# A change to a kernel

A Trainium2 kernel in Tile for eight cores. Each change is traced through the code before it is run; then its result is given, and at the end why.

## The inputs

From the reference program:

~~~python
D_MODEL = 1024
BATCH = 1
SEQ = 2048
DEPTH = 1
CHUNK = 64
LRU_WIDTH = 512
LRU_HEADS = 8
LRU_HEAD_DIM = LRU_WIDTH // LRU_HEADS
LRU_CONV_WIDTH = 4
LRU_C = 8.0
GMLP_WIDTH = 512
GMLP_GROUPS = 4
GMLP_GROUP_DIM = GMLP_WIDTH // GMLP_GROUPS
GMLP_BLOCK = 128
MIX_WIDTH = LRU_WIDTH + GMLP_WIDTH
IN_COLS = 2 * LRU_WIDTH + 2 * GMLP_WIDTH
D_FF = 3 * D_MODEL
FFN_CONV_WIDTH = 3
N_MOD = 6
EPS = 1e-6
kernel_name = "hybrid_rglru_gmlp_convffn_block"
_first_inputs = setup_float32
_narrow_inputs = setup_float32
~~~

The reference program's inputs, by name, type and shape, before any split over the cores:

~~~text
x: bfloat16 [1, 2048, 1024]
c: bfloat16 [1, 1024]
w_ada: bfloat16 [1, 1024, 6144]
b_ada: bfloat16 [1, 6144]
g_mix_pre: bfloat16 [1, 1024]
g_mix_post: bfloat16 [1, 1024]
w_in: bfloat16 [1, 1024, 2048]
conv_w: bfloat16 [1, 4, 512]
conv_b: bfloat16 [1, 512]
w_rgate: bfloat16 [1, 8, 64, 64]
b_rgate: bfloat16 [1, 8, 64]
w_igate: bfloat16 [1, 8, 64, 64]
b_igate: bfloat16 [1, 8, 64]
lru_a: bfloat16 [1, 512]
v_norm_g: bfloat16 [1, 512]
v_norm_b: bfloat16 [1, 512]
w_spatial: bfloat16 [1, 4, 128, 128]
b_spatial: bfloat16 [1, 4, 128]
g_lru_out: bfloat16 [1, 512]
g_gmlp_out: bfloat16 [1, 512]
w_out: bfloat16 [1, 1024, 1024]
g_ffn_pre: bfloat16 [1, 1024]
g_ffn_post: bfloat16 [1, 1024]
w_up: bfloat16 [1, 1024, 6144]
ffn_conv_w: bfloat16 [1, 3, 6144]
ffn_conv_b: bfloat16 [1, 6144]
w_down: bfloat16 [1, 3072, 1024]
~~~

## The kernel

This version passes the check below.

~~~python
import contextlib
from concourse import bass, mybir
from concourse.libnrt import (
    TRN2_NUM_CORES_PER_NODE,
    PhysicalAddress,
    get_dma_mask_from_physical,
    logical_to_physical_core_id,
)
from concourse.masks import make_identity
AF = mybir.ActivationFunctionType
OP = mybir.AluOpType
F32 = mybir.dt.float32
BF = mybir.dt.bfloat16
AX = mybir.AxisListType
ET = mybir.EngineType
EPS = 1e-6
ALL8 = ("core_a", "core_b", "hbm")
EARLY = 8
def input_shard_spec():
    return {"c": (None, ALL8), "w_ada": (None, ALL8, None)}
def kernel(tc, ins, outs):
    nc = tc.nc
    ins = {k: v[:] for k, v in ins.items()}
    out = outs[0][:][0]
    x = ins["x"][0]
    groups = [list(range(8))]
    w_in, w_out, w_up, w_down = (ins[k][0] for k in ("w_in", "w_out", "w_up", "w_down"))
    w_ada = ins["w_ada"][0]
    sync_dep = mybir.DependencyInfo(mybir.DependencyClass.Sync, mybir.DependencyReason.DATA)
    with (
        tc.sbuf_pool(name="const", bufs=1) as cp,
        tc.sbuf_pool(name="ring", bufs=8) as wp,
        tc.sbuf_pool(name="work", bufs=2) as tp,
        tc.psum_pool(name="ps", bufs=8) as pp,
        contextlib.ExitStack() as stack,
        tc.manual_schedule(engines={ET.PE, ET.Activation, ET.DVE, ET.Pool, ET.SP}),
    ):
        mp = stack.enter_context(tc.sbuf_pool(name="mid", bufs=1))
        def ps(shape=(128, 512), dt=F32):
            return pp.tile(list(shape), dt, tag="ps", name="ps")
        def rows(ap):
            return ap.flatten().rearrange("(r p) -> r p", p=128)
        V, A, P, T = nc.vector, nc.scalar, nc.gpsimd, nc.tensor
        flight = []
        def stream(dst, src, after=None):
            d = nc.sync.dma_start(out=dst, in_=src)
            if len(flight) >= 3:
                tc.add_manual_dep(d.ins, flight[-3], sync_dep, reason="bounded queue")
            if after is not None:
                tc.add_manual_dep(d.ins, after, sync_dep, reason="after a send")
            flight.append(d.ins.name)
        def kmaj(w, c0, after=None, nm="wk"):
            t = wp.tile([128, 8, 512], BF, tag="w", name=nm)
            src = w[:, c0 : c0 + 512].rearrange("(k p) c -> p k c", p=128)
            stream(t[:, 0:4, :], src[:, 0:4, :])
            stream(t[:, 4:8, :], src[:, 4:8, :], after)
            return t
        def rmaj(w, r0, after=None, nm="wr"):
            t = wp.tile([128, 4, 1024], BF, tag="w", name=nm)
            src = w[r0 : r0 + 512, :].rearrange("(k p) c -> p k c", p=128)
            stream(t[:, 0:2, :], src[:, 0:2, :])
            stream(t[:, 2:4, :], src[:, 2:4, :], after)
            return t
        ones = cp.tile([128, 512], BF, name="ones")
        V.memset(ones[:], 1.0)
        xb = cp.tile([128, 2, 1024], BF, name="xb")
        xh = mp.tile([4, 1024], BF, name="xh")
        spid = nc.sync.partition_id()
        for dst, row, n in ((xb[:, 1, :], spid * 256 + 128, 128), (xh[:], (spid * 256 + 2044) % 2048, 4),
                            (xb[:, 0, :], spid * 256, 128)):
            nc.sync.dma_start(out=dst, in_=x[bass.ds(row, n), :])
        c_t = cp.tile([128, 1], BF, name="c_t")
        A.dma_start(out=c_t[:], in_=ins["c"].rearrange("a p -> p a"))
        ada01 = mp.tile([128, 2048], BF, tag="m4a", name="ada01")
        A.dma_start(out=ada01[:, 0:1024], in_=w_ada[:, 0:1024])
        A.dma_start(out=ada01[:, 1024:2048], in_=w_ada[:, 1024:2048])
        la = cp.tile([128, 4], BF, name="la")
        A.dma_start(out=la[:], in_=ins["lru_a"][0].rearrange("(b p) -> p b", p=128))
        dum = cp.tile([128, 1], F32, name="dum")
        A.activation(dum[:], ones[:, 0:1], AF.Tanh)
        def rowset(names, eng, nm):
            n = sum(k for _, k in names)
            t = mp.tile([n, 128], BF, name=nm)
            off, pos = {}, 0
            for name, k in names:
                eng.dma_start(out=t[pos : pos + k, :], in_=rows(ins[name]))
                off[name] = pos
                pos += k
            return t, off
        pE, offE = rowset(
            [("b_ada", 48), ("g_mix_pre", 8), ("conv_w", 16), ("conv_b", 4), ("b_rgate", 4), ("b_igate", 4)], P, "pE"
        )
        parts, everys = [], []
        for i, n in enumerate((16, 8, 24)):
            parts.append(cp.tile([128, n], F32, name=f"part{i}"))
            everys.append(cp.tile([128, 8, n], F32, name=f"every{i}"))
        class Gather:
            def __init__(self, dst, name):
                self.dst = dst
                self.ctx = tc.collective(replica_groups=groups, shared_outs=[dst], sems=1, stream=name)
                self.cc = self.ctx.__enter__()
            def send(self, src):
                cc = self.cc
                (recv,) = cc.sems
                inc = cc.remote_dma_broadcast_einops(self.dst, src, remote_sem=recv, repeat="R p f -> S p R f")
                cc.wait_inc(recv, inc, acquire=[self.dst])
                self.ctx.__exit__(None, None, None)
        x_mod0 = Gather(everys[0][:], "mod0")
        ident = cp.tile([128, 128], BF, name="ident")
        make_identity(nc, ident[:])
        mhalf = cp.tile([128, 2], F32, name="mhalf")
        V.memset(mhalf[:], -0.5)
        mrow = cp.tile([128, 8], F32, name="mrow")
        V.memset(mrow[:], 1.0)
        V.memset(mrow[:, 0:1], 0.0)
        cA = cp.tile([128, 4, 9], F32, name="cA")
        cH = cp.tile([128, 4, 9], F32, name="cH")
        V.memset(cA[:], 0.0)
        V.memset(cH[:], 0.0)
        hall = cp.tile([128, 9, 16], BF, name="hall")
        V.memset(hall[:, 0, :], 0.0)
        wg = []
        for nm in ("w_rgate", "w_igate"):
            t = cp.tile([128, 4, 128], BF, name="bd_" + nm)
            V.memset(t[:], 0.0)
            wg.append(t)
        zeros = mp.tile([128, 256], F32, name="zeros")
        V.memset(zeros[:], 0.0)
        vpid = V.partition_id()
        mask = cp.tile([128, 1], F32, name="mask")
        V.tensor_copy(out=mask[:], in_=mrow[:, bass.ds(vpid, 1)])
        def tiny(nm, n=1, p=128, bufs=2):
            return tp.tile([p, n], F32, tag=nm, name=nm, bufs=bufs)
        def pw(dst, src):
            n = src.shape[-1]
            P.tensor_tensor(out=dst, in0=src, in1=mhalf[: src.shape[0], 0:n], op=OP.pow)
        def keep_busy(n):
            pw_ = ps()
            for _ in range(n):
                T.matmul(pw_[:], lhsT=ones[:, 0:128], rhs=ones[:], start=True, stop=True)
        keep_busy(5)
        cth = cp.tile([128, 1], F32, name="cth")
        A.activation(cth[:], c_t[:], AF.Tanh, scale=0.5)
        chalf = cp.tile([128, 1], F32, name="chalf")
        V.tensor_scalar(out=chalf[:], in0=c_t[:], scalar1=0.5, scalar2=None, op0=OP.mult)
        cact = cp.tile([128, 1], BF, name="cact")
        V.scalar_tensor_tensor(out=cact[:], in0=cth[:], scalar=1.0, in1=chalf[:], op0=OP.add, op1=OP.mult)
        def mod_mm(pm, src, b0, b1):
            for b in range(b0, b1):
                T.matmul(pm[:, b : b + 1], lhsT=src[:, b * 128 : (b + 1) * 128], rhs=cact[:], start=True, stop=True)
        pm0 = ps((128, 16))
        mod_mm(pm0, ada01, 0, 8)
        keep_busy(3)
        mod_mm(pm0, ada01, 8, 16)
        ab = cp.tile([128, 4], F32, name="ab")
        e = cp.tile([128, 4], F32, name="e")
        d = cp.tile([128, 4], F32, name="d")
        s = cp.tile([128, 4], F32, name="s")
        s2 = cp.tile([128, 4], F32, name="s2")
        acc = cp.tile([128, 4], F32, name="acc")
        relu = cp.tile([128, 4], F32, name="relu")
        sp = cp.tile([128, 4], F32, name="sp")
        sp2 = cp.tile([128, 4], F32, name="sp2")
        spm4 = cp.tile([128, 4], F32, name="spm4")
        def softplus():
            yield V.tensor_scalar(out=d[:], in0=e[:], scalar1=2.0, scalar2=None, op0=OP.add)
            yield V.reciprocal(out=d[:], in_=d[:])
            yield V.tensor_tensor(out=s[:], in0=e[:], in1=d[:], op=OP.mult)
            yield V.tensor_tensor(out=s2[:], in0=s[:], in1=s[:], op=OP.mult)
            yield V.tensor_scalar(out=acc[:], in0=s2[:], scalar1=1.0 / 15, scalar2=None, op0=OP.mult)
            for kk in (13, 11, 9, 7, 5, 3):
                yield V.scalar_tensor_tensor(
                    out=acc[:], in0=acc[:], scalar=1.0 / kk, in1=s2[:], op0=OP.add, op1=OP.mult
                )
            yield V.tensor_scalar(
                out=relu[:], in0=la[:], scalar1=-1.0, scalar2=0.0, op0=OP.mult, op1=OP.max
            )
            yield V.scalar_tensor_tensor(out=acc[:], in0=acc[:], scalar=1.0, in1=s[:], op0=OP.add, op1=OP.mult)
            yield V.scalar_tensor_tensor(
                out=sp[:], in0=acc[:], scalar=2.0, in1=relu[:], op0=OP.mult, op1=OP.add
            )
            yield V.tensor_scalar(out=sp2[:], in0=sp[:], scalar1=2.0, scalar2=None, op0=OP.mult)
            yield V.tensor_scalar(out=spm4[:], in0=sp[:], scalar1=-4.0, scalar2=None, op0=OP.mult)
        soft = softplus()
        def step(n):
            for _ in range(n):
                next(soft, None)
        xn = mp.tile([128, 2, 1024], BF, tag="m4b", name="xn")
        scr = tp.tile([128, 1024], BF, tag="scq", name="scq")
        xhs = mp.tile([4, 1024], BF, name="xhs")
        sah, sch, rh = tiny("sah"), tiny("sch"), tiny("rh")
        sums = {t: (tiny("sa"), tiny("sb"), tiny("sc"), tiny("r")) for t in (1, 0)}
        rx = {}
        def stat_a(t):
            sa, sb, sc, r = sums[t]
            A.activation(scr[:, 0:512], xb[:, t, 0:512], AF.Square, accum_out=sa[:])
            V.scalar_tensor_tensor(
                out=scr[:, 512:1024], in0=xb[:, t, 512:1024], scalar=1.0, in1=xb[:, t, 512:1024],
                op0=OP.mult, op1=OP.mult, accum_out=sb[:],
            )
        def stat_b(t):
            sa, sb, sc, r = sums[t]
            V.tensor_scalar(out=sc[:], in0=sb[:], scalar1=sa[:], scalar2=1024 * EPS, op0=OP.add, op1=OP.add)
            pw(r[:], sc[:])
            rx[t] = r
        def xnorm(t):
            V.tensor_scalar(
                out=xn[:, t, :], in0=xb[:, t, :], scalar1=rx[t][:], scalar2=32.0, op0=OP.mult, op1=OP.mult
            )
        stat_a(1)
        A.activation(xhs[:], xh[:], AF.Square, accum_out=sah[0:4])
        stat_b(1)
        p0_copy = V.tensor_copy(out=parts[0][:], in_=pm0[:, 0:16]).ins.name
        x_mod0.send(parts[0][:])
        x_mod1 = Gather(everys[1][:], "mod1")
        stat_a(0)
        A.activation(ab[:], la[:], AF.Abs)
        A.activation(e[:], ab[:], AF.Exp, scale=-1.0)
        V.tensor_scalar(out=sch[0:4], in0=sah[0:4], scalar1=1024 * EPS, scalar2=None, op0=OP.add)
        pw(rh[0:4], sch[0:4])
        xnorm(1)
        stat_b(0)
        step(1)
        V.tensor_scalar(out=xhs[:], in0=xh[:], scalar1=rh[0:4], scalar2=32.0, op0=OP.mult, op1=OP.mult)
        step(1)
        xnorm(0)
        cE = cp.tile([128, 84], F32, name="cE")
        ptE = ps((128, 84), BF)
        banks = [ps((128, 3, 260), BF) for _ in range(3)]
        def bank(k, lo, hi):
            return banks[k // 3][:, k % 3, lo:hi]
        def transp(t):
            for k in range(8):
                T.transpose(bank(k, 4 + t * 128, 132 + t * 128), xn[:, t, k * 128 : (k + 1) * 128], ident[:])
        transp(1)
        T.transpose(ptE[:], pE[:], ident[0:84, 0:84])
        A.copy(cE[:], ptE[:])
        for k in range(8):
            T.transpose(bank(k, 0, 4), xhs[:, k * 128 : (k + 1) * 128], ident[0:4, 0:4])
        sh1 = cp.tile([128, 16], F32, name="sh1")
        V.tensor_reduce(out=sh1[:], in_=everys[0][:].rearrange("p r f -> p f r"), axis=AX.X, op=OP.add)
        def colE(name, i=0, n=1):
            return cE[:, offE[name] + i : offE[name] + i + n]
        transp(0)
        keep_busy(1)
        dconv = mp.tile([128, 4, 4, 128], BF, name="dconv")
        def diag(b, eng):
            for k in range(4):
                w = colE("conv_w", 4 * k + b)
                if eng is V:
                    step(1)
                    V.tensor_scalar(out=dconv[:, b, k, :], in0=ident[:], scalar1=w, scalar2=None, op0=OP.mult)
                else:
                    A.activation(dconv[:, b, k, :], ident[:], AF.Copy, scale=w)
        S1 = cp.tile([128, 8], F32, name="S1")
        V.tensor_tensor(out=sh1[:], in0=sh1[:], in1=colE("b_ada", 0, 16), op=OP.add)
        V.scalar_tensor_tensor(
            out=S1[:], in0=sh1[:, 8:16], scalar=1.0, in1=colE("g_mix_pre", 0, 8), op0=OP.add, op1=OP.mult
        )
        hT = mp.tile([128, 8, 288], BF, name="hT")
        def modulate(eng, dst, src, k, S, sh):
            if eng is V:
                V.tensor_scalar(
                    out=dst, in0=src, scalar1=S[:, k : k + 1], scalar2=sh[:, k : k + 1], op0=OP.mult, op1=OP.add
                )
            else:
                A.activation(dst, src, AF.Identity, scale=S[:, k : k + 1], bias=sh[:, k : k + 1])
        KORD = (0, 3, 1, 2, 4, 5, 6, 7)
        for k in KORD:
            modulate(A if k // 3 == 1 else V, hT[:, k, 28:288], bank(k, 0, 260), k, S1, sh1)
            step(1)
        diag(0, V)
        diag(1, A)
        diag(2, A)
        win = {}
        t = wp.tile([128, 8, 512], BF, tag="w", name="win0")
        src0 = w_in[:, 0:512].rearrange("(k p) c -> p k c", p=128)
        stream(t[:, 0:4, :], src0[:, 0:4, :])
        stream(t[:, 4:6, :], src0[:, 4:6, :], p0_copy)
        stream(t[:, 6:8, :], src0[:, 6:8, :])
        win[0] = t
        for i, nm in enumerate(("w_rgate", "w_igate")):
            wv = ins[nm][0].rearrange("(b two) i j -> two i b j", two=2)
            for h in range(2):
                nc.sync.dma_start(out=wg[i][h * 64 : h * 64 + 64, :, h * 64 : h * 64 + 64], in_=wv[h])
        ada2 = mp.tile([128, 1024], BF, name="ada2")
        stream(ada2[:], w_ada[:, 2048:3072])
        win[3] = kmaj(w_in, 1536, None, "win3")
        win[2] = kmaj(w_in, 1024, None, "win2")
        win[1] = kmaj(w_in, 512, None, "win1")
        wout = {}
        wout[0] = rmaj(w_out, 0, None, "wout0")
        wsp = mp.tile([128, 4, 128], BF, name="wsp")
        P.dma_start(out=wsp[:], in_=ins["w_spatial"][0].rearrange("g i j -> i g j"))
        vnb = mp.tile([128, 512], BF, name="vnb")
        P.dma_start(out=vnb[:], in_=ins["v_norm_b"].broadcast_to([128, 512]))
        bsp = mp.tile([1, 512], BF, name="bsp")
        P.dma_start(out=bsp[:], in_=ins["b_spatial"].rearrange("a g i -> a (g i)"))
        pL, offL = rowset(
            [("g_mix_post", 8), ("g_ffn_pre", 8), ("g_ffn_post", 8), ("g_lru_out", 4), ("g_gmlp_out", 4),
             ("v_norm_g", 4)], P, "pL",
        )
        pb = mp.tile([96, 128], BF, name="pb")
        pc = mp.tile([96, 128], BF, name="pc")
        fcw = rows(ins["ffn_conv_w"])
        P.dma_start(out=pb[:], in_=fcw[0:96, :])
        P.dma_start(out=pc[0:48, :], in_=fcw[96:144, :])
        P.dma_start(out=pc[48:96, :], in_=rows(ins["ffn_conv_b"]))
        av = mp.tile([128, 4, 256], F32, name="av")
        qv = mp.tile([128, 4, 256], F32, name="qv")
        hl = mp.tile([128, 4, 256], F32, name="hl")
        Ac = mp.tile([128, 4, 256], F32, name="Ac")
        carry = cp.tile([128, 2, 4], F32, name="carry")
        pz, zbs, pxs, xcbs, pgs, tis = {}, {}, {}, {}, {}, {}
        def z_mm(b, lo=0, hi=8):
            if lo == 0:
                pz[b] = ps((128, 259))
            for k in KORD[lo:hi]:
                T.matmul(
                    pz[b][:], lhsT=win[0][:, k, b * 128 : (b + 1) * 128], rhs=hT[:, k, 29:288],
                    start=(k == 0), stop=(k == 7),
                )
        def z_out(b):
            zbs[b] = tp.tile([128, 259], BF, tag="zb", name="zb", bufs=3)
            V.tensor_copy(out=zbs[b][:, 3:259], in_=pz[b][:, 3:259])
            V.tensor_scalar(out=zbs[b][:, 0:3], in0=pz[b][:, 0:3], scalar1=mask[:], scalar2=None, op0=OP.mult)
        def conv_mm(b):
            pxs[b] = ps((128, 256))
            for k in range(4):
                T.matmul(
                    pxs[b][:], lhsT=dconv[:, b, k, :], rhs=zbs[b][:, k : k + 256], start=(k == 0), stop=(k == 3)
                )
        def conv_out(b):
            xcbs[b] = tp.tile([128, 256], BF, tag="xcb", name="xcb", bufs=4)
            V.tensor_scalar(out=xcbs[b][:], in0=pxs[b][:], scalar1=colE("conv_b", b), scalar2=None, op0=OP.add)
        def gates_mm(b):
            pgs[b] = ps((128, 2, 256))
            for i in range(2):
                row = offE[("b_rgate", "b_igate")[i]] + b
                T.matmul(
                    pgs[b][:, i, :], lhsT=pE[:], rhs=ident[0:84, row : row + 1].broadcast_to([84, 256]),
                    start=True, stop=False,
                )
                T.matmul(pgs[b][:, i, :], lhsT=wg[i][:, b, :], rhs=xcbs[b][:], start=False, stop=True)
        def gate_act(b):
            tri = tp.tile([128, 2, 256], F32, tag="tri", name="tri")
            A.activation(tri[:], pgs[b][:], AF.Tanh, scale=0.5)
            A.activation(av[:, b, :], tri[:, 0, :], AF.Exp, scale=spm4[:, b : b + 1], bias=spm4[:, b : b + 1])
            A.activation(qv[:, b, :], tri[:, 0, :], AF.Tanh, scale=sp2[:, b : b + 1], bias=sp2[:, b : b + 1])
            tis[b] = tri
        def gate_in(b):
            ti = tis[b][:, 1, :]
            if b < 3:
                P.tensor_tensor(out=ti, in0=ti, in1=xcbs[b][:], op=OP.mult)
                P.tensor_tensor(out=hl[:, b, :], in0=ti, in1=xcbs[b][:], op=OP.add)
            else:
                V.scalar_tensor_tensor(out=hl[:, b, :], in0=ti, scalar=1.0, in1=xcbs[b][:], op0=OP.add, op1=OP.mult)
        def gate_vec(b):
            V.scalar_tensor_tensor(
                out=hl[:, b, :], in0=av[:, b, :], scalar=1.0, in1=hl[:, b, :], op0=OP.add, op1=OP.mult
            )
        def decay_scan(b):
            V.tensor_tensor_scan(
                out=Ac[:, b, :], data0=av[:, b, :], data1=zeros[:], initial=1.0, op0=OP.mult, op1=OP.add
            )
        uT = mp.tile([128, 2, 4, 128], BF, name="uT")
        gT = mp.tile([128, 2, 4, 128], BF, name="gT")
        vn = mp.tile([128, 2, 512], BF, name="vn")
        pv, pu, pg = {}, {}, {}
        def v_mm(t, k0=0, k1=8):
            if k0 == 0:
                pv[t] = ps()
            for k in range(k0, k1):
                T.matmul(
                    pv[t][:], lhsT=hT[:, k, 32 + t * 128 : 160 + t * 128], rhs=win[3][:, k, :],
                    start=(k == 0), stop=(k == 7),
                )
        def c_mm(dst, t, w):
            dst[t] = ps((128, 4, 128))
            for b in range(4):
                for k in range(8):
                    T.matmul(
                        dst[t][:, b, :], lhsT=w[:, k, b * 128 : (b + 1) * 128],
                        rhs=hT[:, k, 32 + t * 128 : 160 + t * 128], start=(k == 0), stop=(k == 7),
                    )
        def colL(name, i=0, n=1):
            return cL[:, offL[name] + i : offL[name] + i + n]
        wsT = mp.tile([128, 4, 128], BF, name="wsT")
        Tb = mp.tile([128, 4, 128], F32, name="Tb")
        cL = cp.tile([128, 36], F32, name="cL")
        fcol = cp.tile([128, 192], F32, name="fcol")
        call = cp.tile([128, 8, 8], F32, name="call")
        gcs = {}
        def mod_cols(i, b0, n, name):
            m = cp.tile([128, n], F32, name=name)
            V.tensor_reduce(out=m[:], in_=everys[i][:].rearrange("p r f -> p f r"), axis=AX.X, op=OP.add)
            V.tensor_tensor(out=m[:], in0=m[:], in1=colE("b_ada", b0, n), op=OP.add)
            return m
        def gate_cols(nm, m):
            gcs[nm] = cp.tile([128, 8], BF, name="gc" + nm)
            V.scalar_tensor_tensor(
                out=gcs[nm][:], in0=m, scalar=32.0, in1=colL(nm, 0, 8), op0=OP.mult, op1=OP.mult
            )
        def gate_rows(nm, G):
            for half in range(2):
                pG = ps()
                for k in range(4):
                    kk = half * 4 + k
                    T.matmul(
                        pG[:, k * 128 : (k + 1) * 128], lhsT=gcs[nm][:, kk : kk + 1].broadcast_to([128, 128]),
                        rhs=ident[:], start=True, stop=True,
                    )
                A.copy(G[:, half * 512 : (half + 1) * 512], pG[:])
        z_mm(0, 0, 4)
        z_mm(1, 0, 4)
        z_mm(0, 4, 8)
        z_mm(1, 4, 8)
        z_out(0)
        step(20)
        z_mm(2, 0, 4)
        conv_mm(0)
        z_out(1)
        conv_out(0)
        z_mm(2, 4, 8)
        gates_mm(0)
        conv_mm(1)
        gate_act(0)
        diag(3, V)
        conv_out(1)
        z_mm(3, 0, 4)
        gates_mm(1)
        z_out(2)
        gate_act(1)
        conv_mm(2)
        z_mm(3, 4, 8)
        conv_out(2)
        z_out(3)
        gates_mm(2)
        gate_act(2)
        conv_mm(3)
        gate_in(0)
        decay_scan(0)
        conv_out(3)
        gate_in(1)
        pm1 = ps((128, 8))
        gates_mm(3)
        gate_act(3)
        gate_in(2)
        mod_mm(pm1, ada2, 0, 8)
        ptL = ps((128, 36), BF)
        T.transpose(ptL[:], pL[:], ident[0:36, 0:36])
        pt = ps((128, 192), BF)
        T.transpose(pt[:, 0:96], pb[:], ident[0:96, 0:96])
        T.transpose(pt[:, 96:192], pc[:], ident[0:96, 0:96])
        ptW = ps((128, 4, 128), BF)
        for g in range(4):
            T.transpose(ptW[:, g, :], wsp[:, g, :], ident[:])
        gate_vec(0)
        decay_scan(1)
        V.tensor_copy(out=parts[1][:], in_=pm1[:, 0:8])
        x_mod1.send(parts[1][:])
        x_carry = Gather(call[:], "carry")
        v_mm(1)
        gate_vec(1)
        decay_scan(2)
        gate_vec(2)
        gate_in(3)
        decay_scan(3)
        gate_vec(3)
        V.tensor_copy(out=carry[:, 0, :], in_=Ac[:, :, 255])
        V.tensor_copy(out=wsT[:], in_=ptW[:])
        P.memset(wsT[64:128, :, 0:64], 0.0)
        V.tensor_copy(out=cL[:], in_=ptL[:])
        for b in range(0, 4, 2):
            A.activation(qv[:, b : b + 2, :], qv[:, b : b + 2, :], AF.Sqrt, scale=0.25)
        A.copy(fcol[:], pt[:])
        c_mm(pu, 1, win[2])
        def bx(b):
            (P if b > 1 else V).tensor_tensor(out=hl[:, b, :], in0=hl[:, b, :], in1=qv[:, b, :], op=OP.mult)
        def state_scan(b):
            V.tensor_tensor_scan(
                out=hl[:, b, :], data0=av[:, b, :], data1=hl[:, b, :], initial=0.0, op0=OP.mult, op1=OP.add
            )
        md1 = mod_cols(1, 16, 8, "md1")
        gate_cols("g_mix_post", md1[:])
        bx(2)
        bx(3)
        bx(0)
        bx(1)
        for b in range(4):
            state_scan(b)
        h_copy = V.tensor_copy(out=carry[:, 1, :], in_=hl[:, :, 255]).ins.name
        c_mm(pg, 1, win[1])
        pT = ps((128, 4, 128))
        for g in range(4):
            T.matmul(pT[:, g, :], lhsT=vnb[:, g * 128 : (g + 1) * 128], rhs=wsT[:, g, :], start=True, stop=False)
            T.matmul(pT[:, g, :], lhsT=ones[0:1, 0:128], rhs=bsp[:, g * 128 : (g + 1) * 128], start=False, stop=True)
        v_mm(0)
        c_mm(pu, 0, win[2])
        gv, mv, rvs = {}, {}, {}
        def v_stats(t):
            gv[t] = tp.tile([128, 512], F32, tag="gv", name="gv")
            A.activation(gv[t][:], pv[t][:], AF.Gelu_apprx_tanh)
            st = tp.tile([128, 6], F32, tag="st", name="st")
            V.bn_stats(out=st[:], in_=gv[t][:])
            mv[t] = tp.tile([128, 2], F32, tag="mv", name="mv")
            V.bn_aggr(out=mv[t][:], in_=st[:])
            ve = tiny("ve")
            V.tensor_scalar(out=ve[:], in0=mv[t][:, 1:2], scalar1=EPS, scalar2=None, op0=OP.add)
            rvs[t] = tiny("rv")
            pw(rvs[t][:], ve[:])
        def v_norm(t):
            V.tensor_scalar(
                out=vn[:, t, :], in0=gv[t][:], scalar1=mv[t][:, 0:1], scalar2=rvs[t][:], op0=OP.subtract, op1=OP.mult
            )
        yb = mp.tile([128, 8, 2, 128], BF, tag="m4b", name="yb")
        ysq = mp.tile([128, 8, 2, 128], BF, tag="m4a", name="ysq")
        hin = cp.tile([128, 4], F32, name="hin")
        sms = {}
        def gmlp_mm(t):
            sms[t] = ps((128, 4, 128))
            for g in range(4):
                T.matmul(
                    sms[t][:, g, :], lhsT=vn[:, t, g * 128 : (g + 1) * 128], rhs=wsT[:, g, :], start=True, stop=True
                )
        def gmlp(t):
            sm = tp.tile([128, 4, 128], BF, tag="h", name="sm")
            for g in range(4):
                V.scalar_tensor_tensor(
                    out=sm[:, g, :], in0=sms[t][:, g, :], scalar=colL("v_norm_g", g), in1=Tb[:, g, :],
                    op0=OP.mult, op1=OP.add,
                )
            yield
            V.tensor_tensor(out=yb[:, 4:8, t, :], in0=sm[:], in1=uT[:, t], op=OP.mult)
            A.activation(ysq[:, 4:8, t, :], yb[:, 4:8, t, :], AF.Square)
            yield
        def lru_out(t):
            h = tp.tile([128, 4, 128], BF, tag="h", name="h")
            for b in range(4):
                V.scalar_tensor_tensor(
                    out=h[:, b, :], in0=Ac[:, b, t * 128 : t * 128 + 128], scalar=hin[:, b : b + 1],
                    in1=hl[:, b, t * 128 : t * 128 + 128], op0=OP.mult, op1=OP.add,
                )
            yield
            V.tensor_tensor(out=yb[:, 0:4, t, :], in0=h[:], in1=gT[:, t], op=OP.mult)
            A.activation(ysq[:, 0:4, t, :], yb[:, 0:4, t, :], AF.Square)
            yield
        x_carry.send(carry[:].rearrange("p a b -> p (a b)"))
        x_mod2 = Gather(everys[2][:], "mod2")
        wout[1] = wp.tile([128, 4, 1024], BF, tag="w", name="wout1")
        src1 = w_out[512:1024, :].rearrange("(k p) c -> p k c", p=128)
        stream(wout[1][:, 0:2, :], src1[:, 0:2, :], h_copy)
        stream(wout[1][:, 2:4, :], src1[:, 2:4, :])
        ada35 = wp.tile([128, 3072], BF, tag="w", name="ada35")
        stream(ada35[:], w_ada[:, 3072:6144])
        wup = {}
        for j in range(6):
            for q in range(2):
                wup[j, q] = kmaj(w_up, q * 3072 + j * 512, None, "wup")
        wdn = [rmaj(w_down, j * 512, None, "wdn") for j in range(6)]
        def row_scale(eng, part, b):
            g = colL(("g_lru_out", "g_gmlp_out")[part], b)
            if eng is V:
                V.tensor_scalar(out=wout[part][:, b, :], in0=wout[part][:, b, :], scalar1=g, scalar2=None, op0=OP.mult)
            else:
                A.activation(wout[part][:, b, :], wout[part][:, b, :], AF.Copy, scale=g)
        v_stats(1)
        row_scale(A, 0, 0)
        A.activation(gT[:, 1], pg[1][:], AF.Gelu_apprx_tanh)
        A.activation(uT[:, 1], pu[1][:], AF.Gelu_apprx_tanh)
        A.copy(Tb[:], pT[:])
        G1 = cp.tile([128, 1024], BF, name="G1")
        gate_rows("g_mix_post", G1)
        row_scale(A, 0, 1)
        row_scale(A, 0, 2)
        cS = cp.tile([128, 4, 9], F32, name="cS")
        V.tensor_copy(out=cA[:, :, 1:9], in_=call[:, :, 0:4].rearrange("p r b -> p b r"))
        V.tensor_copy(out=cH[:, :, 1:9], in_=call[:, :, 4:8].rearrange("p r b -> p b r"))
        def fl(t):
            return t[:].rearrange("p b r -> p (b r)")
        V.tensor_tensor_scan(out=fl(cS), data0=fl(cA), data1=fl(cH), initial=0.0, op0=OP.mult, op1=OP.add)
        V.tensor_copy(out=hin[:].unsqueeze(2), in_=cS[:, :, bass.ds(vpid, 1)])
        list(lru_out(1))
        v_norm(1)
        gmlp_mm(1)
        row_scale(V, 0, 3)
        row_scale(V, 1, 0)
        row_scale(V, 1, 1)
        list(gmlp(1))
        row_scale(V, 1, 2)
        row_scale(V, 1, 3)
        v_stats(0)
        A.activation(uT[:, 0], pu[0][:], AF.Gelu_apprx_tanh)
        x2 = cp.tile([128, 2, 1024], F32, name="x2")
        xn2 = cp.tile([128, 2, 1024], BF, name="xn2")
        h2T = cp.tile([128, 8, 288], BF, name="h2T")
        wo = {}
        def wo_mm(t, part):
            if t not in wo:
                wo[t] = (ps((128, 2)), {})
            pss, banks_ = wo[t]
            for half in range(2):
                p_ = ps()
                for b in range(4):
                    T.matmul(
                        p_[:], lhsT=yb[:, part * 4 + b, t, :],
                        rhs=wout[part][:, b, half * 512 : half * 512 + 512], start=(b == 0), stop=(b == 3),
                    )
                banks_[part, half] = p_
                if half == 0:
                    for b in range(4):
                        T.matmul(
                            pss[:, part : part + 1], lhsT=ysq[:, part * 4 + b, t, :], rhs=ones[:, 0:1],
                            start=(b == 0), stop=(b == 3),
                        )
        H = (slice(0, 512), slice(512, 1024))
        def wo_norm(t, G, p0, p1):
            pss, banks_ = wo[t]
            yo = tp.tile([128, 1024], BF, tag="yob", name="yo")
            yq = tp.tile([128, 1024], BF, tag="yq", name="yq")
            ss = tiny("ss", 2)
            rys = {}
            def ry_of(part):
                ssy, rys[part] = tiny(f"ssy{part}"), tiny(f"ry{part}")
                V.tensor_scalar(
                    out=ssy[:], in0=pss[:, part : part + 1], scalar1=1.0 / 512, scalar2=EPS, op0=OP.mult, op1=OP.add
                )
                pw(rys[part][:], ssy[:])
            ry_of(p0)
            for half in range(2):
                A.activation(yo[:, H[half]], banks_[p0, half][:], AF.Copy, scale=rys[p0][:])
            yield
            ry_of(p1)
            yield
            for half in range(2):
                V.scalar_tensor_tensor(
                    out=yo[:, H[half]], in0=banks_[p1, half][:], scalar=rys[p1][:], in1=yo[:, H[half]],
                    op0=OP.mult, op1=OP.add,
                )
            yield
            for half in range(2):
                sc_ = tp.tile([128, 512], BF, tag="sc_", name="sc_")
                A.activation(sc_[:], yo[:, H[half]], AF.Square, accum_out=ss[:, half : half + 1])
            yield
            for half in range(2):
                V.tensor_tensor(out=yq[:, H[half]], in0=yo[:, H[half]], in1=G[:, H[half]], op=OP.mult)
            s1, ro = tiny("s1"), tiny("ro")
            V.tensor_scalar(
                out=s1[:], in0=ss[:, 0:1], scalar1=ss[:, 1:2], scalar2=1024 * EPS, op0=OP.add, op1=OP.add
            )
            pw(ro[:], s1[:])
            yield
            ss3 = tiny("ss3", 2)
            scq = tp.tile([128, 1024], BF, tag="scq", name="scq")
            for half in range(2):
                V.scalar_tensor_tensor(
                    out=x2[:, t, H[half]], in0=yq[:, H[half]], scalar=ro[:], in1=xb[:, t, H[half]],
                    op0=OP.mult, op1=OP.add,
                )
            yield
            for half in range(2):
                A.activation(scq[:, H[half]], x2[:, t, H[half]], AF.Square, accum_out=ss3[:, half : half + 1])
            yield
            s3, r2, r32 = tiny("s3"), tiny("r2"), tiny("r32")
            V.tensor_scalar(
                out=s3[:], in0=ss3[:, 0:1], scalar1=ss3[:, 1:2], scalar2=1024 * EPS, op0=OP.add, op1=OP.add
            )
            pw(r2[:], s3[:])
            yield
            V.tensor_scalar(out=r32[:], in0=r2[:], scalar1=32.0, scalar2=None, op0=OP.mult)
            V.tensor_scalar(
                out=xn2[:, t, 0:512], in0=x2[:, t, 0:512], scalar1=r2[:], scalar2=32.0, op0=OP.mult, op1=OP.mult
            )
            A.activation(xn2[:, t, 512:1024], x2[:, t, 512:1024], AF.Copy, scale=r32[:])
            yield
        def h2(t):
            for half in range(2):
                bank_ = ps((128, 4, 128), BF)
                for k in range(4):
                    kk = half * 4 + k
                    T.transpose(bank_[:, k, :], xn2[:, t, kk * 128 : (kk + 1) * 128], ident[:])
                for k in range(4):
                    kk = half * 4 + k
                    modulate((V, A)[half], h2T[:, kk, 32 + t * 128 : 160 + t * 128], bank_[:, k, :], kk, S2, sh2)
        c_mm(pg, 0, win[1])
        wo_mm(1, 0)
        n1 = wo_norm(1, G1, 0, 1)
        next(n1)
        wo_mm(1, 1)
        lru0 = lru_out(0)
        A.activation(gT[:, 0], pg[0][:], AF.Gelu_apprx_tanh)
        next(lru0)
        next(n1)
        v_norm(0)
        pm2 = ps((128, 24))
        mod_mm(pm2, ada35, 0, 24)
        V.tensor_copy(out=parts[2][:], in_=pm2[:, 0:24])
        next(n1)
        x_mod2.send(parts[2][:])
        x_halo = Gather(hall[:, 1:9, :], "halo")
        next(n1)
        next(lru0, None)
        gmlp_mm(0)
        next(n1)
        gmlp0 = gmlp(0)
        next(gmlp0)
        wo_mm(0, 0)
        next(n1)
        next(gmlp0, None)
        n0 = wo_norm(0, G1, 0, 1)
        next(n1)
        wo_mm(0, 1)
        next(n0)
        md = mod_cols(2, 24, 24, "md")
        S2 = cp.tile([128, 8], F32, name="S2")
        V.scalar_tensor_tensor(
            out=S2[:], in0=md[:, 8:16], scalar=1.0, in1=colL("g_ffn_pre", 0, 8), op0=OP.add, op1=OP.mult
        )
        sh2 = md[:, 0:8]
        next(n1)
        next(n0)
        next(n1)
        h2(1)
        hs_ = cp.tile([128, 8, 2], BF, name="hs_")
        V.tensor_copy(out=hs_[:], in_=h2T[:, :, 286:288])
        x_halo.send(hs_[:].rearrange("p a b -> p (a b)"))
        next(n0)
        next(n0)
        gate_cols("g_ffn_post", md[:, 16:24])
        act = cp.tile([128, 24, 256], BF, name="act")
        ub = cp.tile([128, EARLY, 2, 258], BF, name="ub")
        def up_mm(f, q, c0, n):
            pf = ps((128, n))
            for k in (0, 4, 1, 5, 2, 6, 3, 7):
                T.matmul(
                    pf[:], lhsT=wup[f // 4, q][:, k, (f % 4) * 128 : (f % 4 + 1) * 128],
                    rhs=h2T[:, k, 30 + c0 : 30 + c0 + n], start=(k == 0), stop=(k == 7),
                )
            return pf
        def up_keep(f, c0, n):
            for q in range(2):
                pf = up_mm(f, q, c0, n)
                A.copy(ub[:, f, q, c0 : c0 + n], pf[:])
        def taps(f, srcs, own=None):
            halves = []
            for q in range(2):
                fb = q * 24 + f
                u = srcs[q]
                cv = own[q] if own else tp.tile([128, 256], F32, tag=f"cv{q}", name="cv")
                A.activation(
                    cv[:], u[:, 2:258], AF.Identity, scale=fcol[:, 96 + fb : 97 + fb],
                    bias=fcol[:, 144 + fb : 145 + fb],
                )
                co = own[2 + q] if own else tp.tile([128, 256], BF, tag=f"co{q}", name="co")
                def tap(eng, dst, j):
                    w = fcol[:, j * 48 + fb : j * 48 + fb + 1]
                    if eng is V:
                        V.scalar_tensor_tensor(
                            out=dst[:], in0=u[:, j : j + 256], scalar=w, in1=cv[:], op0=OP.mult, op1=OP.add
                        )
                    else:
                        pr = own[5 + j]
                        P.tensor_tensor(out=pr[:], in0=u[:, j : j + 256], in1=w.broadcast_to([128, 256]), op=OP.mult)
                        P.tensor_tensor(out=dst[:], in0=pr[:], in1=cv[:], op=OP.add)
                eng = P if own and q else V
                tap(eng, cv, 1)
                tap(eng, co, 0)
                halves.append(co)
            def finish():
                ge = own[4] if own else tp.tile([128, 256], BF, tag="ge", name="ge")
                A.activation(ge[:], halves[0][:], AF.Gelu_apprx_tanh)
                P.tensor_tensor(out=act[:, f, :], in0=ge[:], in1=halves[1][:], op=OP.mult)
            return finish
        for f in range(EARLY):
            up_keep(f, 130, 128)
            next(n0, None)
        for _ in n0:
            pass
        h2(0)
        V.tensor_copy(
            out=h2T[:, :, 30:32],
            in_=hall[:, bass.ds(vpid, 1), :].rearrange("p r (k c) -> p (r k) c", k=8),
        )
        for f in range(EARLY):
            up_keep(f, 0, 130)
        stack.close()
        lp = stack.enter_context(tc.sbuf_pool(name="late", bufs=1, reuse_waits="tile"))
        gats = [
            [lp.tile([128, n_, 1024], BF, name=f"gat{t}_{k}") for k, n_ in enumerate((1,) * 7)]
            for t in range(2)
        ]
        fo = lp.tile([128, 2, 1024], BF, name="fo")
        G2 = lp.tile([128, 1024], BF, name="G2")
        yof = [lp.tile([128, 1024], F32, name=f"yof{t}") for t in range(2)]
        gate_rows("g_ffn_post", G2)
        own_ = [lp.tile([128, 256], d_, name=f"own{i}") for i, d_ in enumerate((F32, F32, BF, BF, BF, F32, F32))]
        pend = None
        kept = list(range(EARLY))
        for i, f in enumerate(range(EARLY, 24)):
            todo = [taps(f, [up_mm(f, q, 0, 258) for q in range(2)])]
            if kept and i % 2 == 0:
                g = kept.pop(0)
                todo.append(taps(g, [ub[:, g, q, :] for q in range(2)], own_))
            for p_ in pend or ():
                p_()
            pend = todo
        for p_ in pend:
            p_()
        assert not kept
        chunks = [(0, 512), (512, 256), (768, 256)]
        FORD = list(range(EARLY, 24)) + list(range(EARLY))
        def down(t):
            pd = []
            for c0, n in chunks:
                p_ = ps((128, n))
                for f in FORD:
                    T.matmul(
                        p_[:], lhsT=act[:, f, t * 128 : t * 128 + 128], rhs=wdn[f // 4][:, f % 4, c0 : c0 + n],
                        start=(f == FORD[0]), stop=(f == FORD[-1]),
                    )
                pd.append(p_)
            return pd
        def final(t, pd):
            yo = yof[t]
            ss = tiny("ssf", 3)
            for i, (c0, n) in enumerate(chunks):
                sc_ = tp.tile([128, 512], BF, tag="sc_", name="sc_")
                A.activation(sc_[:, 0:n], pd[i][:], AF.Square, accum_out=ss[:, i : i + 1])
                V.tensor_tensor(out=yo[:, c0 : c0 + n], in0=pd[i][:], in1=G2[:, c0 : c0 + n], op=OP.mult)
                if i == 1:
                    sab = tiny("sab")
                    V.tensor_scalar(
                        out=sab[:], in0=ss[:, 0:1], scalar1=ss[:, 1:2], scalar2=1024 * EPS, op0=OP.add, op1=OP.add
                    )
            s1, ro = tiny("s1"), tiny("ro")
            V.tensor_tensor(out=s1[:], in0=ss[:, 2:3], in1=sab[:], op=OP.add)
            pw(ro[:], s1[:])
            for half in range(2):
                hs = slice(half * 512, (half + 1) * 512)
                V.scalar_tensor_tensor(
                    out=fo[:, t, hs], in0=yo[:, hs], scalar=ro[:], in1=x2[:, t, hs], op0=OP.mult, op1=OP.add
                )
        def open_gather(t):
            ctx = tc.collective(
                replica_groups=groups, shared_outs=[g_[:] for g_ in gats[t]], sems=7, stream=f"gather{t}"
            )
            return ctx, ctx.__enter__()
        def gather(t, ctx, cc):
            ov = out.rearrange("(r t p) d -> t p r d", r=8, p=128)[t]
            for arm in tc.SwitchCoreId([ET.Pool, ET.SP], n=512):
                rank = arm.logical % 8
                if rank == 0:
                    nc.sync.dma_start(out=ov[:, 0, :], in_=fo[:, t, :])
                    cc.wait_entry_barrier(synchronizes=[g_[:] for g_ in gats[t]])
                    for i in (0, 1, 3, 4, 5, 2, 6):
                        cc.wait_inc(cc.sems[i], 8, acquire=[gats[t][i][:]])
                        nc.sync.dma_start(out=ov[:, i + 1, :], in_=gats[t][i][:, 0, :])
                else:
                    phys0 = logical_to_physical_core_id(
                        (arm.logical - rank) % TRN2_NUM_CORES_PER_NODE, arm.node_id_4, trn_type="TRN2"
                    )
                    mask_ = get_dma_mask_from_physical(arm.pa.phys, phys0)
                    eng = [e_ for e_ in range(16) if mask_ >> e_ & 1]
                    assert len(eng) >= 8
                    pa0 = PhysicalAddress.from_phys(phys0, node_id=arm.node_id_4)
                    i = rank - 1
                    cc.remote_dma(
                        gats[t][i][:, 0, :], fo[:, t, :], remote_sem=cc.sems[i],
                        pid=pa0.pnc, routing_id=pa0.rid, dma_engine_mask=sum(1 << e_ for e_ in eng[:8]),
                    )
            ctx.__exit__(None, None, None)
        for t in range(2):
            opened = open_gather(t)
            pd = down(t)
            final(t, pd)
            gather(t, *opened)
~~~

## The check

Each version is built for the chip and then run in the instruction-level simulator with its race detector on. The run must end, and the outputs must be finite and agree with the reference within bounds. A version can fail by a data race, a semaphore race, a deadlock, NaN or inf, wrong values, a read of memory that it has not written, or a refusal by the build. The simulator fills memory that was never written with NaN and refuses most reads of bytes that still belong to an earlier tile. Tile gives a tile its slot at its first write; tiles of one tag take their slots in the order in which the code first writes them, while other ready work may be reordered; a deadlock over slots is found when the kernel is built.

## Change 1, to the kernel above

~~~diff
--- before.py
+++ after.py
@@ -496,7 +496,6 @@
             T.matmul(pT[:, g, :], lhsT=vnb[:, g * 128 : (g + 1) * 128], rhs=wsT[:, g, :], start=True, stop=False)
             T.matmul(pT[:, g, :], lhsT=ones[0:1, 0:128], rhs=bsp[:, g * 128 : (g + 1) * 128], start=False, stop=True)
         v_mm(0)
-        c_mm(pu, 0, win[2])
         gv, mv, rvs = {}, {}, {}
         def v_stats(t):
             gv[t] = tp.tile([128, 512], F32, tag="gv", name="gv")
@@ -569,10 +568,9 @@
         A.activation(gT[:, 1], pg[1][:], AF.Gelu_apprx_tanh)
         A.activation(uT[:, 1], pu[1][:], AF.Gelu_apprx_tanh)
         A.copy(Tb[:], pT[:])
-        G1 = cp.tile([128, 1024], BF, name="G1")
-        gate_rows("g_mix_post", G1)
         row_scale(A, 0, 1)
         row_scale(A, 0, 2)
+        G1 = cp.tile([128, 1024], BF, name="G1")
         cS = cp.tile([128, 4, 9], F32, name="cS")
         V.tensor_copy(out=cA[:, :, 1:9], in_=call[:, :, 0:4].rearrange("p r b -> p b r"))
         V.tensor_copy(out=cH[:, :, 1:9], in_=call[:, :, 4:8].rearrange("p r b -> p b r"))
@@ -584,13 +582,11 @@
         v_norm(1)
         gmlp_mm(1)
         row_scale(V, 0, 3)
+        list(gmlp(1))
         row_scale(V, 1, 0)
         row_scale(V, 1, 1)
-        list(gmlp(1))
         row_scale(V, 1, 2)
         row_scale(V, 1, 3)
-        v_stats(0)
-        A.activation(uT[:, 0], pu[0][:], AF.Gelu_apprx_tanh)
         x2 = cp.tile([128, 2, 1024], F32, name="x2")
         xn2 = cp.tile([128, 2, 1024], BF, name="xn2")
         h2T = cp.tile([128, 8, 288], BF, name="h2T")
@@ -682,35 +678,39 @@
                 for k in range(4):
                     kk = half * 4 + k
                     modulate((V, A)[half], h2T[:, kk, 32 + t * 128 : 160 + t * 128], bank_[:, k, :], kk, S2, sh2)
-        c_mm(pg, 0, win[1])
         wo_mm(1, 0)
         n1 = wo_norm(1, G1, 0, 1)
+        gate_rows("g_mix_post", G1)
+        v_stats(0)
         next(n1)
         wo_mm(1, 1)
+        c_mm(pg, 0, win[1])
         lru0 = lru_out(0)
+        next(n1)
+        v_norm(0)
+        next(n1)
+        next(n1)
         A.activation(gT[:, 0], pg[0][:], AF.Gelu_apprx_tanh)
+        c_mm(pu, 0, win[2])
+        gmlp_mm(0)
+        pm2 = ps((128, 24))
+        mod_mm(pm2, ada35, 0, 24)
+        A.activation(uT[:, 0], pu[0][:], AF.Gelu_apprx_tanh)
+        next(n1)
+        V.tensor_copy(out=parts[2][:], in_=pm2[:, 0:24])
+        x_mod2.send(parts[2][:])
+        x_halo = Gather(hall[:, 1:9, :], "halo")
         next(lru0)
         next(n1)
-        v_norm(0)
-        pm2 = ps((128, 24))
-        mod_mm(pm2, ada35, 0, 24)
-        V.tensor_copy(out=parts[2][:], in_=pm2[:, 0:24])
-        next(n1)
-        x_mod2.send(parts[2][:])
-        x_halo = Gather(hall[:, 1:9, :], "halo")
         next(n1)
         next(lru0, None)
-        gmlp_mm(0)
-        next(n1)
+        wo_mm(0, 0)
+        n0 = wo_norm(0, G1, 0, 1)
         gmlp0 = gmlp(0)
         next(gmlp0)
-        wo_mm(0, 0)
-        next(n1)
         next(gmlp0, None)
-        n0 = wo_norm(0, G1, 0, 1)
-        next(n1)
+        next(n0)
         wo_mm(0, 1)
-        next(n0)
         md = mod_cols(2, 24, 24, "md")
         S2 = cp.tile([128, 8], F32, name="S2")
         V.scalar_tensor_tensor(
@@ -718,8 +718,8 @@
         )
         sh2 = md[:, 0:8]
         next(n1)
+        next(n1)
         next(n0)
-        next(n1)
         h2(1)
         hs_ = cp.tile([128, 8, 2], BF, name="hs_")
         V.tensor_copy(out=hs_[:], in_=h2T[:, :, 286:288])
@@ -774,22 +774,23 @@
         for f in range(EARLY):
             up_keep(f, 130, 128)
             next(n0, None)
-        for _ in n0:
-            pass
-        h2(0)
-        V.tensor_copy(
-            out=h2T[:, :, 30:32],
-            in_=hall[:, bass.ds(vpid, 1), :].rearrange("p r (k c) -> p (r k) c", k=8),
-        )
+            if f == EARLY - 2:
+                for _ in n0:
+                    pass
+                h2(0)
+                V.tensor_copy(
+                    out=h2T[:, :, 30:32],
+                    in_=hall[:, bass.ds(vpid, 1), :].rearrange("p r (k c) -> p (r k) c", k=8),
+                )
         for f in range(EARLY):
             up_keep(f, 0, 130)
         stack.close()
         lp = stack.enter_context(tc.sbuf_pool(name="late", bufs=1, reuse_waits="tile"))
         gats = [
-            [lp.tile([128, n_, 1024], BF, name=f"gat{t}_{k}") for k, n_ in enumerate((1,) * 7)]
+            [lp.tile([128, n_, 512], BF, name=f"gat{t}_{k}") for k, n_ in enumerate((3, 2, 2, 3, 2, 1, 1))]
             for t in range(2)
         ]
-        fo = lp.tile([128, 2, 1024], BF, name="fo")
+        fos = [[lp.tile([128, 512], BF, name=f"fo{t}_{h_}") for h_ in range(2)] for t in range(2)]
         G2 = lp.tile([128, 1024], BF, name="G2")
         yof = [lp.tile([128, 1024], F32, name=f"yof{t}") for t in range(2)]
         gate_rows("g_ffn_post", G2)
@@ -798,29 +799,35 @@
         kept = list(range(EARLY))
         for i, f in enumerate(range(EARLY, 24)):
             todo = [taps(f, [up_mm(f, q, 0, 258) for q in range(2)])]
-            if kept and i % 2 == 0:
+            if kept and i % 3 == 0:
                 g = kept.pop(0)
                 todo.append(taps(g, [ub[:, g, q, :] for q in range(2)], own_))
             for p_ in pend or ():
                 p_()
             pend = todo
-        for p_ in pend:
-            p_()
-        assert not kept
+        pend += [lambda: None]
         chunks = [(0, 512), (512, 256), (768, 256)]
         FORD = list(range(EARLY, 24)) + list(range(EARLY))
+        LATE = 24 - EARLY
         def down(t):
-            pd = []
-            for c0, n in chunks:
-                p_ = ps((128, n))
-                for f in FORD:
+            pd = [ps((128, n)) for _, n in chunks]
+            def mm(i, fs):
+                c0, n = chunks[i]
+                for f in fs:
                     T.matmul(
-                        p_[:], lhsT=act[:, f, t * 128 : t * 128 + 128], rhs=wdn[f // 4][:, f % 4, c0 : c0 + n],
+                        pd[i][:], lhsT=act[:, f, t * 128 : t * 128 + 128], rhs=wdn[f // 4][:, f % 4, c0 : c0 + n],
                         start=(f == FORD[0]), stop=(f == FORD[-1]),
                     )
-                pd.append(p_)
+            if t == 0:
+                for i in range(3):
+                    mm(i, FORD[:LATE])
+                for i in range(3):
+                    mm(i, FORD[LATE:])
+            else:
+                for i in range(3):
+                    mm(i, FORD)
             return pd
-        def final(t, pd):
+        def final(t, pd, send=None):
             yo = yof[t]
             ss = tiny("ssf", 3)
             for i, (c0, n) in enumerate(chunks):
@@ -833,16 +840,17 @@
                         out=sab[:], in0=ss[:, 0:1], scalar1=ss[:, 1:2], scalar2=1024 * EPS, op0=OP.add, op1=OP.add
                     )
             s1, ro = tiny("s1"), tiny("ro")
-            V.tensor_tensor(out=s1[:], in0=ss[:, 2:3], in1=sab[:], op=OP.add)
-            pw(ro[:], s1[:])
+            A.activation(s1[:], ss[:, 2:3], AF.Sqrt, bias=sab[:])
+            V.reciprocal(out=ro[:], in_=s1[:])
             for half in range(2):
                 hs = slice(half * 512, (half + 1) * 512)
                 V.scalar_tensor_tensor(
-                    out=fo[:, t, hs], in0=yo[:, hs], scalar=ro[:], in1=x2[:, t, hs], op0=OP.mult, op1=OP.add
-                )
+                    out=fos[t][half][:], in0=yo[:, hs], scalar=ro[:], in1=x2[:, t, hs], op0=OP.mult, op1=OP.add
+                )
+        GROUPS = [(0, (0, 1, 3)), (0, (4, 5)), (0, (2, 6)), (1, (0, 1, 3)), (1, (4, 5)), (1, (2,)), (1, (6,))]
         def open_gather(t):
             ctx = tc.collective(
-                replica_groups=groups, shared_outs=[g_[:] for g_ in gats[t]], sems=7, stream=f"gather{t}"
+                replica_groups=groups, shared_outs=[g_[:] for g_ in gats[t]], sems=len(GROUPS), stream=f"gather{t}"
             )
             return ctx, ctx.__enter__()
         def gather(t, ctx, cc):
@@ -850,11 +858,18 @@
             for arm in tc.SwitchCoreId([ET.Pool, ET.SP], n=512):
                 rank = arm.logical % 8
                 if rank == 0:
-                    nc.sync.dma_start(out=ov[:, 0, :], in_=fo[:, t, :])
+                    for half in range(2):
+                        nc.sync.dma_start(out=ov[:, 0, half * 512 : half * 512 + 512], in_=fos[t][half][:])
                     cc.wait_entry_barrier(synchronizes=[g_[:] for g_ in gats[t]])
-                    for i in (0, 1, 3, 4, 5, 2, 6):
-                        cc.wait_inc(cc.sems[i], 8, acquire=[gats[t][i][:]])
-                        nc.sync.dma_start(out=ov[:, i + 1, :], in_=gats[t][i][:, 0, :])
+                    for (half, who), g_, sem in zip(GROUPS, gats[t], cc.sems):
+                        cc.wait_inc(sem, 8 * len(who), acquire=[g_[:]])
+                        for j, i in enumerate(who):
+                            if j and who[j - 1] == i - 1:
+                                continue
+                            n_ = 1 + (i + 1 in who)
+                            nc.sync.dma_start(
+                                out=ov[:, i + 1 : i + 1 + n_, half * 512 : half * 512 + 512], in_=g_[:, j : j + n_, :]
+                            )
                 else:
                     phys0 = logical_to_physical_core_id(
                         (arm.logical - rank) % TRN2_NUM_CORES_PER_NODE, arm.node_id_4, trn_type="TRN2"
@@ -863,14 +878,26 @@
                     eng = [e_ for e_ in range(16) if mask_ >> e_ & 1]
                     assert len(eng) >= 8
                     pa0 = PhysicalAddress.from_phys(phys0, node_id=arm.node_id_4)
-                    i = rank - 1
-                    cc.remote_dma(
-                        gats[t][i][:, 0, :], fo[:, t, :], remote_sem=cc.sems[i],
-                        pid=pa0.pnc, routing_id=pa0.rid, dma_engine_mask=sum(1 << e_ for e_ in eng[:8]),
-                    )
+                    for half in range(2):
+                        for k, (h_, who) in enumerate(GROUPS):
+                            if h_ == half and rank - 1 in who:
+                                cc.remote_dma(
+                                    gats[t][k][:, who.index(rank - 1), :], fos[t][half][:], remote_sem=cc.sems[k],
+                                    pid=pa0.pnc, routing_id=pa0.rid,
+                                    dma_engine_mask=sum(1 << e_ for e_ in eng[:8]),
+                                )
             ctx.__exit__(None, None, None)
         for t in range(2):
             opened = open_gather(t)
             pd = down(t)
+            if t == 0:
+                for g in kept:
+                    pend.append(taps(g, [ub[:, g, q, :] for q in range(2)], own_))
+                    for p_ in pend:
+                        p_()
+                    pend = []
+                sq_ = tiny("sq_")
+                A.activation(sq_[:], G2[:, 0:1], AF.Square)
+                A.activation(sq_[:], sq_[:], AF.Sqrt)
             final(t, pd)
             gather(t, *opened)
~~~

### Trace

1. Hunks in order.
 - Removes `c_mm(pu, 0, win[2])` after `v_mm(0)`: one PSUM bank, `win[2]`.
 - Moves `gate_rows("g_mix_post", G1)` (two banks), `list(gmlp(1))`, `v_stats(0)` and the `uT[:, 0]` Gelu.
 - Reorders `wo_mm`, `n1`, `lru0`, `gmlp0`, `pm2`, `x_mod2` and `n0`.
 - Moves `h2(0)` and the halo copy into trip `f == EARLY - 2`.
 - Splits the `gats` into half-width tiles (3, 2, 2, 3, 2, 1, 1) and replaces `fo` by `fos`.
 - Takes kept blocks at `i % 3 == 0`, and replaces the drain of `pend` and `assert not kept` by `pend += [lambda: None]`.
 - Splits `down(0)` at `LATE`, and changes the norm in `final` to Sqrt and reciprocal.
 - Sends by `GROUPS`; the remaining kept blocks run after `down(0)`.

2. Do PSUM slots run out in the reordered middle? Tag `ps` has 8. At `wo_mm(1, 0)` live are pv0, the two product banks and `pss`, with sms1 awaiting its already emitted V readers. `gate_rows` adds two, both read by the `A.copy` right after. `wo_mm(1, 1)` adds two and `c_mm(pg, 0)` one, by which time pv0 has its Gelu emitted. At `pm2` live are at most pg0, pu0, sms0 and pm2, plus n1's banks, whose readers are steps 1 to 3, all emitted by then. No reader needs later PE work.

3. Does each moved read follow its write? `v_norm(0)` follows `v_stats(0)`; `gmlp_mm(0)` follows `v_norm(0)`. `gT[:, 0]` follows `c_mm(pg, 0)` and precedes the second `lru0` step. `uT[:, 0]` follows `c_mm(pu, 0)` and precedes `gmlp0`. `G1` is written before n1's fifth step. Both `lru0` steps precede `wo_mm(0, 0)`, and both `gmlp0` steps precede `wo_mm(0, 1)`. All of these are in order.

4. Are the generator counts right? `wo_norm` has nine yields. n1 is advanced 1, 2, 3, 4, then 5 (before the `parts[2]` copy), 6 and 7 (after `next(lru0)`), 8 and 9 (after `S2`), so `xn2[:, 1]` is complete before `h2(1)`. n0 gets 1 and 2 before `h2(1)`, 3 and 4 after the halo send, then 5 to 9 in trips f = 0 to 4. At f = 6 it is exhausted, and `h2(0)` finds `xn2[:, 0]` written. `up_keep(f, 130, 128)` reads `h2T` columns 160 to 287 only, the t = 1 part, so the early trips do not need `h2(0)`.

5. Does keeping `win[2]` longer block the ring? With 8 slots of tag `w`, `wup[2, 0]` comes to need the slot of `win[2]`, released after `c_mm(pu, 0)`. That work needs `hT` and `win[2]`, both present, and stands on PE ahead of every `up_mm`. No circle is formed.

6. Which blocks of `act` are written when the up loop ends? Trips run i = 0 to 15, f = 8 to 23. Kept blocks pop at i = 0, 3, 6, 9, 12, 15: g = 0, 1, 2, 3, 4, 5. `kept` is left as [6, 7].
 `finish` is the only writer: `P.tensor_tensor(out=act[:, f, :], ...)`. It runs one trip late through `for p_ in pend or ()`. At i = 0 nothing runs; at i = 1 finish(8) and finish(0) run; at i = 15 finish(22) runs. Then `pend = todo` holds finish(23) and finish(5). The removed lines `for p_ in pend: p_()` would have run these. The added line only appends a no-op. So `act[:, 23]`, `act[:, 5]`, `act[:, 6]` and `act[:, 7]` have no writer yet.

7. Does something write them before `down(0)` reads? The final loop is `opened = open_gather(t)`, `pd = down(t)`, and only then `if t == 0: for g in kept: ...`. `down` is a plain function, not a generator, and its `mm` calls are made inside it. `mm(0, FORD[:LATE])` runs f = 8, 9, ..., 22, 23, and its last matmul takes `lhsT=act[:, 23, 0:128]`. finish(23) has not been emitted. Then `mm(i, FORD[LATE:])` runs f = 0 to 7 and reads 5, 6 and 7, unwritten as well.
 Dependencies follow the emitted order, so the read of `act[:, 23]` has no producer to wait for; the later finish is merely ordered after the read. `act` is one `cp` tile with a single use, so no earlier contents fill the gap. The PE takes bytes this kernel never wrote, and the simulator holds NaN there.

8. Could this become a hang instead? finish(23) waits for the matmul as a write after a read; the matmul waits only for written blocks. Nothing waits in a circle. PSUM holds three `pd` banks at that point, so slots do not stop it.

9. Is the tail otherwise sound? In the first `kept` trip `taps(6, ..., own_)` is emitted before `p_()` of finish(5). taps(6) writes `own_[2]` and `own_[3]`, the very tiles that finish(5) reads as `halves`. Block 5 would thus receive block 6's values: a second fault, met later. In the main loop the three-trip spacing avoids this, because finish(g) runs in the next trip.

10. Do the gather counts agree? `GROUPS` has 7 entries with lengths 3, 2, 2, 3, 2, 1, 1, equal to the `gats` shapes. Each sender uses 8 engines and the wait is `8 * len(who)`: 24, 16, 16, 24, 16, 8, 8. For (0, 1, 3), j = 0 moves rows 1 to 2, j = 1 is skipped and j = 2 moves row 4. For (2, 6) two single moves result. In bytes, 14 × 512 × 2 per t equals the earlier 7 × 1024 × 2, and four `fos` of 1024 equal the old 4096. The collective's internals are not printed.

11. Is the new norm legal and equal? `A.activation(s1, ss[:, 2:3], AF.Sqrt, bias=sab[:])` gives sqrt(ss2 + sab), since the Trainium skill's ScalarE page states func(scale * in + bias) with a per-partition bias operand. The reciprocal then replaces the power of -0.5. This closes.

12. Ranking: the read of `act[:, 23]` in `down(0)` comes first and is certain on every schedule, because its writer is emitted later. Blocks 5, 6 and 7 follow in the same call, and the `own_` overwrite after them. The forecast is a read of memory never written, which a NaN in `pd` would also show.

Verdict before the run: it reads memory that it has not written, or goes out of bounds (chance of passing: 3 in 100).

### Result

The version read memory that it had not written, or went out of bounds.

~~~text
concourse.bass_interp.WorkerFailure: Worker process crashed during simulation: 1 (exit code 1), 2 (exit code 1), 3 (exit code 1), 4 (exit code 1), 5 (exit code 1), 6 (exit code 1), 7 (exit code 1), 8 (exit code 1)
Worker 1 raised RuntimeError: Attempt to read data for sbuf tensor act_1052 (id: 172) accessed memory that's uninitialized
(The other workers' errors are in this exception's `raised`, and on stderr.)
~~~

## Trying a fix

Steps 6 and 7 found it: `act_1052` is `act`, read by `down(0)` before `finish` writes blocks 23, 5, 6 and 7. A repair must drain `pend` before `taps(6, ..., own_)` and emit the kept blocks before `down(0)`; PE still takes blocks 8 to 23 first.

~~~diff
--- before.py
+++ after.py
@@ -806,5 +806,7 @@
                 p_()
             pend = todo
-        pend += [lambda: None]
+        for p_ in pend:
+            p_()
+        pend = []
         chunks = [(0, 512), (512, 256), (768, 256)]
         FORD = list(range(EARLY, 24)) + list(range(EARLY))
@@ -890,5 +892,4 @@
         for t in range(2):
             opened = open_gather(t)
-            pd = down(t)
             if t == 0:
                 for g in kept:
@@ -900,4 +901,5 @@
                 A.activation(sq_[:], G2[:, 0:1], AF.Square)
                 A.activation(sq_[:], sq_[:], AF.Sqrt)
+            pd = down(t)
             final(t, pd)
             gather(t, *opened)
~~~

All 24 blocks of `act` now have their writer emitted before `down(0)`, and finish(5) reads `own_` before taps(6) rewrites it; finish(6) likewise precedes taps(7). No tile is added, and the moved work touches no PSUM bank. The remaining risk is the tail that the crash hid: grouped sends, their counts of 24, 16 and 8, and the Sqrt norm. Their counts and shapes agree on recount, so a pass is likely. Chance of passing: 86 in 100.

The patched version passed the check.

By the code, every read of `act` in `down(0)` now has its writer emitted earlier, and the pass agrees with that; it was not run on a chip. The failing message names the tensor `act` but no block, so which block was read first rests on the code. The patch cures the fault and keeps the late kept blocks and the split of `down(0)`. "must ... emit the kept blocks before `down(0)`" is too strong: between `mm(i, FORD[:LATE])` and `mm(i, FORD[LATE:])` would also do. No run tested the drain or the move of `down` alone.

## Why change 1 failed

The order comes from the code, and the deciding rule from the way Tile tracks accesses: a read emitted ahead of its writer has no producer to wait for. Before the change, `for p_ in pend: p_()` and `assert not kept` stood ahead of `down`, so no block could be left over. On a chip (not run) the matmuls would take leftover SBUF bytes into the output, so values would be wrong.

The trace in hindsight. The forecast was right. Steps 6 and 7 decided it, and they hold on recount: six pops, and `down` emitted first. Also recounted: `GROUPS` lengths summing to 14, waits 24, 16, 16, 24, 16, 8, 8, and n0's ninth and last step at f = 4. The result bears out step 8: a read of unwritten memory, not a hang, came first. Step 9's second fault is not in the patched version, which finishes block 5 in the drain and each kept block at once; no run showed that fault by itself. Step 10 left the collective's internals open; the failing message does not reach them, but the patched version ran the grouped sends and passed.

To carry over. When a deferred call that holds a buffer's only writer is moved past a function that emits that buffer's readers, list which blocks are still unwritten at that call, the loop's last pending entries included.
